# A change to a kernel

A Trainium2 kernel in Tile. Each change is traced through the code before it is run; then its result is given, and at the end why.

## The inputs

From the reference program:

~~~python
D_MODEL = 1024
BATCH = 1
SEQ = 256
DEPTH = 2
N_MIXERS = 2
ROPE_THETA = 500000.0
ROT_DIM = 16
Q_BLOCK = 128
NORM_EPS = 1e-6
NEG_INF = -1e30
DA_HEAD_DIM = 64
DA_V_DIM = 2 * DA_HEAD_DIM
DA_HEADS = D_MODEL // DA_V_DIM
NSA_HEAD_DIM = 64
NSA_HEADS = D_MODEL // NSA_HEAD_DIM
NSA_KV_GROUPS = 2
NSA_HEADS_PER_GROUP = NSA_HEADS // NSA_KV_GROUPS
NSA_CMP_BLOCK = 32
NSA_CMP_STRIDE = 16
NSA_CMP_HIDDEN = 4 * NSA_HEAD_DIM
NSA_SEL_BLOCK = 64
NSA_TOP_N = 16
NSA_WINDOW = 512
NSA_FORCE = 1e4
NSA_IN_DIM = NSA_HEADS * NSA_HEAD_DIM + 6 * NSA_KV_GROUPS * NSA_HEAD_DIM + 3 * NSA_HEADS
MOE_GROUPS = 4
MOE_EXPERTS_PER_GROUP = 8
MOE_EXPERTS = MOE_GROUPS * MOE_EXPERTS_PER_GROUP
MOE_TOP_K = 2
MOE_HIDDEN = D_MODEL // 4
HEAD_DIM = 64
D_MIX = D_MODEL
GROUP_W = D_MIX // 4
N_HEADS_A = GROUP_W // HEAD_DIM
N_HEADS_B = GROUP_W // HEAD_DIM
N_GROUPS_C = 4
N_GROUPS_D = 4
MOBA_BLOCK = 256
MOBA_TOPK = 3
QBLOCK = 128
ROPE_DIM = HEAD_DIM // 4
SGU_CHUNK = 128
D_FF = 2816
def setup_inputs(seed=0):
    out = dict(first_inputs(seed))
    for name, value in second_inputs(seed + 1).items():
        if name != "x":
            out[name + "_2"] = value
    return out
def setup_inputs(seed=0):
    import zlib
    import numpy as np
    out = dict(_drawn_inputs(seed))
    spreads = {}
    factors = {'diff_lambda': 7.032,
     'diff_subln_g': 4.088,
     'nsa_cmp_pos': 27.484,
     'nsa_cmp_b1': 31.457,
     'moe_b_group': 22.791,
     'moe_b_expert': 22.981,
     'b_forget_2': 64.0,
     'sgu_ln_g_2': 8.0,
     'sgu_ln_b_2': 31.315,
     'sgu_b_2': 3.593,
     'conv_b_2': 6.704,
     'pool_scale_2': 3.676}
    for name, (base, spread) in spreads.items():
        noise = np.random.default_rng([zlib.crc32(name.encode()), seed]).standard_normal(out[name].shape)
        drawn = base * np.exp(spread * noise) if base else spread * noise
        out[name] = __import__('jax').numpy.asarray(drawn.astype(out[name].dtype))
    for name, factor in factors.items():
        out[name] = (out[name] * factor).astype(out[name].dtype)
    return out
~~~

## The kernel

This version passes the check below. Parts that the changes do not touch are left out, as marked.

~~~python
import math
from contextlib import ExitStack
import numpy as np
import concourse.bass as bass
import concourse.tile as tile
from concourse import mybir
F32 = mybir.dt.float32
F32R = mybir.dt.float32r
BF16 = mybir.dt.bfloat16
I32 = mybir.dt.int32
U32 = mybir.dt.uint32
AF = mybir.ActivationFunctionType
OP = mybir.AluOpType
AX = mybir.AxisListType
PSUM = bass.MemoryType.PSUM
S = 256
D = 1024
KT = D // 128
# ... lines 19 to 23 left out
DFF = 2816
NE = 32
MAGIC = 12582912.0
RING, T1, T2 = 7, 9, 6
NSPLIT = 2
# ... lines 29 to 37 stand in the diff
                  ("ada_b1", 48), ("nsa_cmp_pos", 32), ("ln1_g_2", 16), ("ln1_b_2", 16), ("ln2_g_2", 16), (None, 256),
                  ("conv_b_2", 88), ("ln2_b_2", 16), ("final_g", 8), ("diff_subln_g", 1), ("nsa_cmp_b1", 4),
                  ("sgu_b_2", 8), (None, 384),
                  ("conv_w_2", 264), ("pool_scale_2", 4)):
    if _name is None:
# ... lines 43 to 47 left out
NS = 4
ND = NE - NS
# ... lines 50 to 54 left out
def _quad(rs, s=0):
    return [(32 * i, 32, r, s) for i, r in enumerate(rs)]
STATIC = [_pair(ND, ND + 1), _pair(ND + 2, ND + 3)]
PASSES = [_quad(range(8, 12)), _quad(range(12, 16)), _quad(range(24, 28)), _heavy(0), _pair(5, 6),
          _quad(range(16, 20)), _pair(3, 4), _heavy(1), _quad(range(20, 24)), [(0, 64, 2, 0), (64, 32, 2, 64), (96, 32, 7, 0)]]
REST = [[_heavy(0, 128), _heavy(1, 128), [(0, 64, 2, 96), (64, 32, 2, 160)]],
        [_pair(3, 4, 64), [(0, 32, 5, 64), (32, 32, 6, 64), (64, 32, 7, 32), (96, 32, 8, 32)],
         _quad(range(9, 13), 32), _quad(range(13, 15), 32)],
        [x for e in range(ND, NE) for x in (_heavy(e, 64), [(0, 64, e, 192)])]]
REST_RANKS = [(0, 3), (3, 15), (ND, NE)]
def shape_constants():
    p = np.arange(128)
    cf = np.zeros((128, C_END), np.float32)
    cf[:, C_ID:C_ID + 128] = np.eye(128)
    cf[:, C_NEG:C_NEG + 128] = np.where(p[None, :] > p[:, None], np.float32(NEG), 0)
    cf[:, C_UINC:C_UINC + 128] = p[:, None] <= p[None, :]
    inv_freq = (np.float32(500000.0) ** (-np.arange(0, 16, 2, dtype=np.float32) / np.float32(16))).astype(np.float32)
    pos = np.arange(S, dtype=np.float32)
    ang = pos[:, None] * inv_freq[None, :]
    cos, sin = np.cos(ang).astype(np.float32), np.sin(ang).astype(np.float32)
# ... lines 75 to 81 stand in the diff
    cf[:, C_KR:C_KR + 32] = np.where(e < NS, -16384 * (1 + e), 31 - e)
    cf[:, C_KC:C_KC + 64] = np.where(q % 32 < NS, -16384 * (1 + q % 32), 31 - q % 32)
    cf[:, C_EC] = p % 32
    cf[:, C_CAP:C_CAP + 32] = CAP
    cf[:, C_M8:C_M8 + 8] = p[:, None] % 8 == np.arange(8)[None, :]
    cf[:, C_G8:C_G8 + 240] = np.arange(240)[None, :] == 112 + p[:, None] // 8
    tq = p[:, None] + np.arange(2)[None, :] * 128
    n = np.arange(16)
    ok = (16 * n[None, None, :] + 31 <= tq[:, :, None]) & (n < 15)
    cf[:, C_CMPN:C_CMPN + 32] = np.where(ok, 0, np.float32(NEG)).reshape(128, 32)
    cf[:, C_CMPM:C_CMPM + 32] = ok.reshape(128, 32)
    cf[:, C_BLK:C_BLK + 8] = (p[:, None] // 16) == np.arange(8)[None, :]
    cf[:, C_LSEL:C_LSEL + 4] = (p[:, None] < 8) & (p[:, None] % 4 == np.arange(4)[None, :])
    t = np.arange(S)
    band = np.zeros((S, 4, S), np.float32)
    for g, win in enumerate(POOL_WINDOWS):
        cnt = np.minimum(t + 1, win).astype(np.float32)
        d = t[None, :] - t[:, None]
        band[:, g] = np.where((d >= 0) & (d < win), 1 / cnt[None, :], 0) - (d == 0)
    b = np.zeros((128, 4, 384), np.float32)
    b[:, :, :256] = band[:128]
    b[:, :, 256:] = band[128:, :, 128:]
    return {"const_f": cf, "const_band": b.reshape(128, 1536)}
def emit(tc, A, out, dbg=None):
# ... lines 106 to 108 left out
    with ctx:
        cons = ctx.enter_context(tc.tile_pool(name="cons", bufs=1))
        wp = ctx.enter_context(tc.tile_pool(name="wp", bufs=RING))
        sp = ctx.enter_context(tc.tile_pool(name="sp", bufs=2))
        hp = ctx.enter_context(tc.tile_pool(name="hp", bufs=8))
        tp = ctx.enter_context(tc.tile_pool(name="tp", bufs=2))
        ps = ctx.enter_context(tc.tile_pool(name="ps", bufs=4, space=PSUM))
        def con(shape, name, dt=F32):
            return cons.tile(shape, dt, name=name, tag=name)
        def heap(shape, name, dt=F32):
            return hp.tile(shape, dt, name=name, tag="heap")
        def tmp(shape, name, dt=F32, bufs=None):
            n = int(np.prod(shape[1:])) * (2 if dt == BF16 else 4)
            if n > 1024:
                assert n <= 2048, (name, n)
                return tp.tile(shape, dt, name=name, tag="t2k", bufs=T2)
            if n > 384:
                return tp.tile(shape, dt, name=name, tag="t1k", bufs=T1)
            return tp.tile(shape, dt, name=name, tag=name, bufs=bufs or 2)
        def bank(shape, name, tag="ps", dt=F32):
            return ps.tile(shape, dt, name=name, tag=tag, bufs=4)
# ... lines 130 to 132 left out
        mm = nc.tensor.matmul
        def copy(o, i, eng=0):
            if eng == 0:
                act(o, i, AF.Copy)
            else:
                dve.tensor_copy(o, i)
        vec = heap([128, N_VEC, 128], "vec")
        pool.memset(vec[:, 0, :], 0.0)
        pool.memset(vec[:, 1:, :], 0.0)
        cf = con([128, C_END], "cf")
        nc.sync.dma_start(cf, A["const_f"])
        xn = heap([128, 2, D], "xn")
        pi = con([128, 2], "posi", I32)
        lam = tmp([128, 4, 64], "lam")
        def vload(name, src, eng=nc.sync):
            r0 = VEC_ROWS[name]
            n = src.shape[0]
            while n:
                t, r = divmod(r0, 128)
                m = min(n, 128 - r)
                eng.dma_start(vec[r:r + m, t, :], src[src.shape[0] - n:src.shape[0] - n + m, :])
# ... lines 154 to 173 left out
        ident = cf[:, C_ID:C_ID + 128]
        identb = con([128, 128], "identb", BF16)
# ... lines 176 to 179 left out
        ustrb = con([128, 128], "ustrb", BF16)
        dve.tensor_sub(ustrb, uinc, ident)
        onesb = con([128, 128], "onesb", BF16)
        dve.memset(onesb, 1.0)
        ones = con([128, 1], "ones")
# ... lines 185 to 205 left out
        for k2 in range(KT // 2):
# ... lines 207 to 212 left out
        def wload(src, shape, name="w"):
# ... lines 214 to 225 left out
        def split(w, shape, n=NSPLIT, eng=(dve,) * 8):
# ... lines 227 to 247 left out
        def proj_nat(hh, hl, W, groups, evac, fill=None, fine=0):
            for c0, n in groups:
                for half in range(2):
                    w = wload(kp(W[512 * half:512 * half + 512, c0:c0 + n]), [128, 4, n])
                    fresh = fine > 0
                    wh, wl = first_split(w, [128, 4, n], fine == 1) if fresh else split(w, [128, 4, n])
                    fine -= 1
                    if half == 0:
                        pt = [bank([128, n], "pn", "acc") for _ in range(2)]
# ... lines 257 to 270 left out
        def proj_T(hh, hl, chunk, evac, take, korder=tuple(range(KT))):
            for j in range(4):
# ... lines 273 to 275 left out
                ps_ = [p[:, 0, :], p[:, 1, :] if j < 3 else bank([128, S], "pT", "acc")]
# ... lines 277 to 300 left out
        def ada(i, v):
            box = []
            def step(c):
# ... lines 304 to 314 left out
                row = tmp([128, 256], "adarow")
# ... lines 316 to 324 left out
        def preload(func, after):
            d = tmp([128, 1], "preload")
            act(d, after, func, scale=0.0, bias=ones)
        def moments(n, place, both=True):
            sums, seen = {}, []
            def add(eng, name, x):
# ... lines 331 to 365 left out
        def rsqrt(x, scale, eps, name="rt"):
            shape = list(x.shape)
# ... lines 368 to 385 left out
        def rows(*cols):
# ... lines 387 to 391 left out
        def affine(o, x, scale, bias, on_dve):
            if on_dve:
                dve.tensor_scalar(o, x, scale, bias, op0=OP.mult, op1=OP.add)
            else:
                act(o, x, AF.Identity, scale=scale, bias=bias)
# ... lines 397 to 430 left out
        def rope_tables():
# ... lines 432 to 441 left out
            c3 = math.floor((2 * math.pi - c1 - c2) * 2 ** 27) / 2 ** 27
# ... lines 443 to 459 left out
        def scores(qT, kz, tag):
            s1 = bank([128, 2, 256], "s1", tag)
            mm(s1, qT[:, 128:256], kz, start=True, stop=False, skip_group_check=True)
            s0 = bank([128, 2, 128], "s0", tag)
# ... lines 464 to 507 left out
        def diff_lambda():
# ... lines 509 to 512 left out
            le = tmp([128, 2], "lame")
# ... lines 514 to 517 left out
        def diff_attention(hh, hl, lamf, gate, fill, before_out):
# ... lines 519 to 540 left out
            def head_scores(h):
                s0, s1 = scores(qT[:, h, :], kz[h // 4][:, h % 4, :, :], "acc")
# ... lines 543 to 566 left out
            prev = None
            for h in range(8):
                cur = head_scores(h)
                if prev is not None:
                    head_out(h - 1, prev)
                prev = cur
# ... lines 573 to 593 left out
        def nsa_attention(hh, hl, gate, fill, before_out):
# ... lines 595 to 597 left out
            KZ = heap([128, 2, 2, S], "nkz")
            tc.keep_in_program_order(pool.memset(KZ, 0.0))
            XK = heap([128, 2, 1024], "ncx")
            X = XK[:, 0].rearrange("p (j m c) -> p j m c", j=2, m=16)
# ... lines 602 to 629 left out
            for j in range(2):
# ... lines 631 to 635 left out
                for g in range(2):
                    for half in range(2):
                        rows = slice(64 * half, 64 * half + 64)
# ... lines 639 to 693 left out
            gv = gt.rearrange("p b g h c -> p b (g h c)")
# ... lines 695 to 703 left out
            for b in range(2):
# ... lines 705 to 709 left out
                dve.tensor_add(sc, p.rearrange("p h g n -> p g h n"),
                               cf[:, None, None, C_CMPN + 16 * b:C_CMPN + 16 * b + 16].to_broadcast(bc))
                mx = tmp([128, 2, 8], "cmx")
                dve.tensor_reduce(mx, sc, axis=AX.X, op=OP.max)
                dve.tensor_sub(sc, sc, mx[:, :, :, None].to_broadcast(bc))
                act(sc, sc, AF.Exp)
                dve.tensor_mul(sc, sc, cf[:, None, None, C_CMPM + 16 * b:C_CMPM + 16 * b + 16].to_broadcast(bc))
                sm = tmp([128, 2, 8], "csm")
                dve.tensor_reduce(sm, sc, axis=AX.X, op=OP.add)
                dve.tensor_scalar(sm, sm, 1e-30, None, op0=OP.max)
                dve.reciprocal(sm, sm)
                dve.tensor_mul(sm, sm, gt[:, b, :, :, 0])
                dve.tensor_mul(sc, sc, sm[:, :, :, None].to_broadcast(bc))
                p2 = bank([128, 2, 128], "pct")
                for g in range(2):
                    nc.tensor.transpose(p2[:, g, :], sc[:, g].rearrange("p h n -> p (h n)"), ident)
                dve.tensor_copy(PcT[:, :, b * 128:(b + 1) * 128], p2)
            oh, ol = hilo(None, [128, 8, S], "no")
            def head_scores(h, g):
                s0, s1 = scores(qT[:, h, :], KZ[:, g], "acc")
                mask(s0, s1)
                p0, p1, r = softmax(s0, s1)
# ... lines 732 to 734 left out
            def pair_out(h, pp):
# ... lines 736 to 752 left out
                act(oh[:, h, :], po, AF.Copy)
                dve.tensor_sub(ol[:, h, :], po, oh[:, h, :])
            for h in range(8):
                pp = [head_scores(h, g) for g in range(2)]
                if h == 7:
                    preload(AF.Sqrt, pp[1][1][:, 1, 0:1])
# ... lines 759 to 769 left out
        def router_loads(i):
            wr[i] = con([128, KT, LG], "wr")
            br_[i] = con([128, LG], "br")
            pool.memset(wr[i], 0.0)
            pool.memset(br_[i], -3e38)
# ... lines 775 to 779 left out
            nc.sync.dma_start(br_[i][:, 8:LG], bass.AP(tensor=be.tensor, offset=be.offset, ap=[[0, 128], [1, 32]]))
        def top8(x, name):
            v = tmp([128, 2, 8], name + "v", bufs=1)
            j = tmp([128, 2, 8], name + "i", U32, bufs=1)
            for b in range(2):
# ... lines 785 to 793 stand in the diff
        def eload(w, name, i, e, eng, **kw):
            kt = 2 if name == "down" else KT
            w = w.rearrange("p (k f) -> p k f", k=kt)
            eng.dma_start(w, A["moe_w_" + name][i, e].rearrange("e (p k) f -> p (e k) f", k=kt), **kw)
            return w
        def static_loads(i):
            ring = slots("w", RING) + slots("heap", 3)
            keys = [(nm, e) for P in STATIC for nm in ("gate", "up") for _, _, e, _ in P]
            keys += [("down", e) for P in STATIC for _, _, e, _ in P]
            return ring, {(nm, r): eload(w, nm, i, slice(r - ND, r - ND + 1), nc.sync)
                          for w, (nm, r) in zip(ring, keys)}
        def router(i):
# ... lines 806 to 808 left out
            for c, v in ((0, a), (1, sh)):
                dve.tensor_mul(B8[:, :, c, :], v[:, :, None].to_broadcast([128, KT, 8]),
                               cf[:, None, C_M8:C_M8 + 8].to_broadcast([128, KT, 8]))
            pa = bank([128, 2, 8], "pa2")
            for k in range(KT):
                mm(pa, cf[:, C_G8 + 112 - 16 * k:C_G8 + 240 - 16 * k], B8[:, k], start=(k == 0), stop=(k == KT - 1))
            as2 = tmp([128, 2, 8], "as2", bufs=1)
            dve.tensor_copy(as2, pa)
            wra = tmp([128, KT, LG], "wra")
            dve.tensor_mul(wra, wr[i], a[:, :, None].to_broadcast([128, KT, LG]))
            pb = bank([128, LG], "plb")
            for k in range(KT):
                mm(pb, sh[:, k:k + 1].to_broadcast([128, 128]), wr[i][:, k, :], start=(k == 0), stop=(k == KT - 1))
            lgb = tmp([128, LG], "lgb", bufs=1)
            dve.tensor_add(lgb, pb, br_[i])
            box = []
            squares = moments(1, lambda: [(box[0][:, :, LG], False)])
            def take(k):
                if not box:
                    box.append(bank([128, 2, LG + 1], "plg"))
                pl = box[0]
                for b in range(2):
                    mm(pl[:, b, 0:LG], XT[:, k, 128 * b:128 * b + 128], wra[:, k, :], start=(k == 0 and b == 0),
                       stop=(k == KT - 1), skip_group_check=True)
                squares(k)
            return as2, lgb, box, take
        def moe(i, gate, prepared):
            as2, lgb, (pl,), _ = prepared
            ring, statics = static_loads(i)
            rt = rstd(pl[:, :, LG], EPS)
            lg = tmp([128, 2, LG], "lg", bufs=1)
            for b in range(2):
                dve.scalar_tensor_tensor(lg[:, b, :], pl[:, b, 0:LG], rt[:, b:b + 1], lgb, op0=OP.mult, op1=OP.add)
            hn = [heap([128, 2, D], f"hn{s}", F32R) for s in "hl"]
            xs = heap([128, 2, D], "xs")
            for b in range(2):
                for c in range(2):
                    p = bank([128, 512], "phn")
                    for q in range(4):
                        nc.tensor.transpose(p[:, q * 128:(q + 1) * 128], XT[:, 4 * c + q, b * 128:(b + 1) * 128], ident)
                    pv = p.rearrange("t (p k) -> t k p", k=KT)
                    hv, lv, xv = (x[:, b, :].rearrange("t (k p) -> t k p", k=KT)[:, :, 64 * c:64 * c + 64]
                                  for x in (*hn, xs))
# ... lines 852 to 876 stand in the diff
            mm(pq[:, 0:32], onesb[0:1, 0:64], keyb[:, 0:32], start=False, stop=True, skip_group_check=True)
            for b in range(2):
                mm(pq[:, 32:33], memb[:, b].rearrange("p c e -> p (c e)"), b32[:, 0:1], start=False, stop=False,
                   skip_group_check=True)
            mm(pq[:, 32:33], keyb[:, 32:96], onesb[0:1, 0:1], start=False, stop=True, skip_group_check=True)
            for b in range(2):
                mm(pq[:, 33:34], memb[:, b].rearrange("p c e -> p (c e)"), onesb[:, 0:1], start=False, stop=(b == 1),
# ... lines 884 to 889 left out
            dve.tensor_reduce(erank, krow, axis=AX.X, op=OP.add)
            Q2 = tmp([64, 64], "Q2", bufs=1)
            dve.tensor_scalar(Q2, cf[0:64, C_IB:C_IB + 64], erank, None, op0=OP.is_equal)
            pid = bank([1, 2, 32], "pid")
            mm(pid[:, 0, :], cf[0:64, C_EC:C_EC + 1], Q2[:, 0:32], start=True, stop=True, skip_group_check=True)
            mm(pid[:, 1, :], kcol[:, 1:2], Q2[:, 0:32], start=False, stop=True, skip_group_check=True)
            ids = tmp([1, 2, 32], "ids", I32, bufs=1)
            dve.tensor_copy(ids, pid)
            short = tmp([1, 32], "short", bufs=1)
            dve.tensor_sub(short, pid[:, 1, :], cf[0:1, C_CAP:C_CAP + 32])
            over = tmp([1, 4], "over", bufs=1)
            for c, (lo, hi) in enumerate([(0, NE)] + REST_RANKS):
                dve.tensor_reduce(over[:, c:c + 1], short[:, lo:hi], axis=AX.X, op=OP.max)
# ... lines 903 to 1011 stand in the diff
                return nc.values_load(ids[0:1, c, r:r + 1], engines=[engine], min_val=0, max_val=(NE - 1, S)[c],
                                      skip_runtime_bounds_check_because="a place in a permutation of the experts, or a"
                                      " number of tokens")
            slot = [0]
            ring_order = []
            def load(nm, r):
                if (nm, r) in statics:
                    return statics[nm, r]
                if slot[0] == 0:
                    new = slots("whi", 2) + slots("wlo", 2)
# ... lines 1022 to 1026 left out
                slot[0] += 1
                SP = mybir.EngineType.SP
                if r >= ND:
                    return eload(w, nm, i, slice(r - ND, r - ND + 1), nc.sync)
                kw = {"cond": reg(1, r, SP) > 0} if r >= COND else {}
                return eload(w, nm, i, bass.ds(reg(0, r, SP), 1), nc.sync, **kw)
# ... lines 1033 to 1046 stand in the diff
                    dve.memset(p, 0.0)
                w = [{r: load(nm, r) for r in experts(blocks)} for nm in ("gate", "up")]
                tiles = [id(x.tensor) for y in w for x in y.values()]
                assert len(set(tiles)) == len(tiles)
                for g in range(2):
                    for k in range(KT):
# ... lines 1053 to 1058 stand in the diff
                yl = tmp([128, 512], "yl", F32R)
                act(yh, p, AF.Copy)
                dve.tensor_sub(yl, p, yh)
                for mq in range(4):
                    m = 4 * dh + mq
                    c = slice(128 * mq, 128 * mq + 128)
                    mm(acc[m // 2][:, m % 2, :], yl[:, c], PT, start=(not started[0] and m % 2 == 0), stop=False,
                       skip_group_check=True)
                    mm(acc[m // 2][:, m % 2, :], yh[:, c], PT, start=False, stop=last, skip_group_check=True)
                started[0] = started[0] or dh == 1
            def hidden_T(a):
                pa = bank([128, 2, 128], "paT")
                for f in range(2):
                    nc.tensor.transpose(pa[:, f, :], a[:, f, :], ident)
# ... lines 1073 to 1075 left out
            def down(P, last):
                blocks, a, PT = P
                if last:
                    preload(AF.Sqrt, a[:, 0, 0:1])
                wd = {r: load("down", r) for r in experts(blocks)}
                aT = hidden_T(a)
                for dh in range(2):
                    p = bank([128, 512], "py")
                    if covered(blocks) < 128:
                        dve.memset(p, 0.0)
                    for f in range(2):
                        for row, M, r, s0 in blocks:
                            mm(p[row:row + M, :], aT[:, f, row:row + M], wd[r][:, f, 512 * dh:512 * dh + 512],
                               start=(f == 0), stop=(f == 1), skip_group_check=True)
                    scatter(p, dh, PT, last)
                    if last:
                        for m in range(4 * dh, 4 * dh + 4):
                            ev(m, acc[m // 2][:, m % 2, :])
# ... lines 1094 to 1100 stand in the diff
                    return eload(rest_w[0], nm, i, e, pool)
                p = bank([128, 2, 256], "pgu")
                if covered(blocks) < 128:
                    dve.memset(p, 0.0)
                for g, nm in enumerate(("gate", "up")):
                    for e in experts(blocks):
                        w = rload(nm, e)
                        for row, M, r, s0 in blocks:
                            for k in range(KT if r == e else 0):
                                mm(p[row:row + M, g, :], hg[:, k, row:row + M], w[:, k, :],
                                   start=(g == 0 and k == 0), stop=(k == KT - 1), skip_group_check=True)
                _, a, PT = glu(P, p)
                aT = hidden_T(a)
                py = [bank([128, 512], "py") for _ in range(2)]
                if covered(blocks) < 128:
                    for p in py:
                        dve.memset(p, 0.0)
                for e in experts(blocks):
                    w = rload("down", e)
                    for row, M, r, s0 in blocks:
                        for dh in range(2 if r == e else 0):
                            for f in range(2):
                                mm(py[dh][row:row + M, :], aT[:, f, row:row + M], w[:, f, 512 * dh:512 * dh + 512],
                                   start=(f == 0), stop=(f == 1), skip_group_check=True)
                for dh in range(2):
                    scatter(py[dh], dh, PT, False)
# ... lines 1127 to 1156 stand in the diff
            return rstd(p, EPS)
        def dump(name):
            if name in dbg:
                nc.sync.dma_start(dbg[name], XT)
        def ln_scale(p):
# ... lines 1162 to 1167 left out
            dve.scalar_tensor_tensor(mu, mu, -1.0, rt, op0=OP.mult, op1=OP.mult)
            return rt, mu
        def layer_norm(p, g, b):
            rt, mu = ln_scale(p)
            r, r1 = rows(rt), rows(mu)
            hh, hl = hilo(None, [128, KT, S], "f")
            for k in range(KT):
# ... lines 1175 to 1178 left out
                affine(x, x, g[:, k:k + 1], b[:, k:k + 1], k % 2)
                pool.tensor_sub(hl[:, k, :], x, hh[:, k, :])
            return hh, hl
        def last_norm():
            p, moment = ln_moments()
            on = heap([128, 2, D], "on")
            gb = heap([128, 2, D], "gb")
            for i, nm in enumerate(("ln2_g_2", "ln2_b_2")):
                bcast(gb[:, i, :], A[nm][DEPTH - 1], D)
            def take(k):
                moment(k)
                t = bank([128, 2, 128], "pon")
                for b in range(2):
                    nc.tensor.transpose(t[:, b, :], XT[:, k, b * 128:(b + 1) * 128], ident)
                copy(on[:, :, 128 * k:128 * k + 128], t, 0)
            def finish():
                rt, mu = ln_scale(p)
                for i in range(4):
                    b, c = i // 2, slice(512 * (i % 2), 512 * (i % 2) + 512)
                    x = on[:, b, c]
                    affine(x, x, rt[:, b:b + 1], mu[:, b:b + 1], False)
# ... lines 1200 to 1203 left out
        def add_scaled(m, p):
            dve.scalar_tensor_tensor(XT[:, m, :], XT[:, m, :], ALPHA, p, op0=OP.mult, op1=OP.add)
# ... lines 1206 to 1208 left out
        def second_small(l):
            bfc, lng, lnb = con([128, 4], "bfc"), con([128, 256], "lng"), con([128, 256], "lnb")
            swT, pwz = con([128, 4, 128], "swT"), con([128, 2, 128], "pwz")
# ... lines 1212 to 1221 left out
            def finish():
                p = bank([128, 4, 128], "psw")
                for g in range(4):
                    nc.tensor.transpose(p[:, g, :], sw[:, g, :], ident)
                dve.tensor_mul(swT, p, uinc[:, None, :].to_broadcast([128, 4, 128]))
            return finish
        def mixer(l, hh, hl, rt=None):
            W = A["w_in_2"][l]
            bfc, lng, lnb, swT, pwz = second[l]
            qk2 = heap([128, 2, 2, 512], "mqk")
            qk, qkb = qk2[:, 0], qk2[:, 1]
            vq = heap([128, 2048], "mvq")
# ... lines 1234 to 1300 left out
            def gating():
                gu = gz[:, :, 0:256]
                v = gz[:, :, 256:512].rearrange("p b (g c) -> p b g c", c=64)
                b4 = [128, 2, 4, 64]
# ... lines 1305 to 1327 left out
                pt = bank([128, 2, S], "ptr")
# ... lines 1329 to 1353 left out
            def pair_scores(j):
                s0, s1 = scores(qT[:, j, :], kz[:, j, :, :], "ps")
# ... lines 1356 to 1382 left out
            prev = pair_scores(0)
# ... lines 1384 to 1389 left out
            for j in range(1, 4):
                cur = pair_scores(j)
                pair_out(j - 1, prev)
                prev = cur
# ... lines 1394 to 1400 left out
        def ffn(l, hh, hl):
# ... lines 1402 to 1412 left out
            def up(j):
                W = []
                for side in range(2):
                    c0 = DFF * side + 256 * j
                    w = wload(kp(Wu[:, c0:c0 + 256]), [128, KT, 256])
                    W.append((first_split(w, [128, KT, 256], side == 1) if j == 0 else split(w, [128, KT, 256])) + (bank([128, 2, S], "pup"),))
                sides = [(k, side) for side in range(2) for k in range(KT)]
                for parts, order in ([(0, 1), sorted(sides)], [(2,), sides]) if j == 0 else ([(0, 1, 2), sides],):
                    for k, side in order:
                        wh, wl, p = W[side]
                        for m in range(2):
                            c = slice(m * 128, m * 128 + 128)
                            mm3(p[:, m, :], wh[:, k, c], wl[:, k, c], hh[:, k, :], hl[:, k, :], k == 0 and m == 0,
                                k == KT - 1, parts)
                u = [[conv(W[side][2][:, m, :], (DFF * side) // 128 + 2 * j + m, f"cv{side}{m}") for m in range(2)]
                     for side in range(2)]
                ah = tmp([128, 2, S], "fah", F32R)
                al = tmp([128, 2, S], "fal", F32R)
                for m in range(2):
                    act(u[0][m], u[0][m], AF.Silu)
                    dve.tensor_mul(u[0][m], u[0][m], u[1][m])
                    act(ah[:, m, :], u[0][m], AF.Copy)
                    dve.tensor_sub(al[:, m, :], u[0][m], ah[:, m, :])
                if j == NJ - 1:
                    preload(AF.Sqrt, al[:, 1, 0:1])
                return ah, al
            def down(j, P, take=None):
                ah, al = P
                w = wload(kp(Wd[256 * j:256 * j + 256, :]), [128, 2, D])
                wh, wl = split(w, [128, 2, D], eng=(pool, dve) if take else (dve, dve))
                ms = (0, 2, 4, 6, 1, 3, 5, 7)
                order = [(f, m) for m in ms for f in range(2)] if take else [(f, m) for f in range(2) for m in range(KT)]
                for f, m in order:
                    c = slice(128 * m, 128 * m + 128)
                    mm3(acc[m // 2][:, m % 2, :], wh[:, f, c], wl[:, f, c], ah[:, f, :], al[:, f, :],
                        j == 0 and f == 0 and m % 2 == 0, bool(take) and f == 1)
                    if take and f == 1:
                        add_scaled(m, acc[m // 2][:, m % 2, :])
                        if m:
                            take(ms[ms.index(m) - 1])
            prev = None
            for j in range(NJ):
                cur = up(j)
                if prev is not None:
                    down(j - 1, prev)
                prev = cur
# ... lines 1459 to 1521 left out
        for k2 in range(KT // 2):
# ... lines 1523 to 1554 left out
~~~

## The check

Each version is built for the chip and then run in the instruction-level simulator with its race detector on. The run must end, and the outputs must be finite and agree with the reference within bounds. A version can fail by a data race, a semaphore race, a deadlock, NaN or inf, wrong values, a read of memory that it has not written, or a refusal by the build. The simulator fills memory that was never written with NaN and refuses most reads of bytes that still belong to an earlier tile. Tile gives a tile its slot at its first write; tiles of one tag take their slots in the order in which the code first writes them, while other ready work may be reordered; a deadlock over slots is found when the kernel is built.

## Change 1, to the kernel above

~~~diff
--- before.py
+++ after.py
@@ -29,9 +29,10 @@
 LG = 40
 TAIL = 9
 COND = 16
+IFAT = 7
 POOL_WINDOWS = (2, 4, 8, 16)
 C_ID, C_NEG, C_UINC, C_CS, C_INVF, C_IOTA, C_CMPN, C_CMPM, C_BLK, C_LSEL, C_IB, C_KR, C_KC, C_EC, C_CAP, C_M8, C_G8, C_END = \
-    np.cumsum([0, 128, 128, 128, 64, 8, 256, 32, 32, 8, 4, 64, 32, 64, 1, 32, 8, 240]).tolist()
+    np.cumsum([0, 128, 128, 128, 64, 8, 257, 32, 32, 8, 4, 64, 32, 64, 1, 32, 8, 240]).tolist()
 VEC_ROWS = {}
 _row = 0
 for _name, _n in (("c", 8), ("ada_b0", 48), ("norm_g", 32), (None, 128),
@@ -75,7 +76,7 @@
     cs = np.stack([np.concatenate([cos, cos], 1), np.concatenate([-sin, sin], 1)], 1)
     cf[:, C_CS:C_CS + 64] = cs.reshape(2, 128, 32).transpose(1, 0, 2).reshape(128, 64)
     cf[:, C_INVF:C_INVF + 8] = inv_freq
-    cf[:, C_IOTA:C_IOTA + 256] = np.arange(256)
+    cf[:, C_IOTA:C_IOTA + 257] = np.arange(257)
     q = np.arange(64)
     cf[:, C_IB:C_IB + 64] = np.where(p[:, None] // 32 == q[None, :] // 32, q[None, :] % 32, -1)
     e = np.arange(32)
@@ -785,9 +786,7 @@
                 dve.max(v[:, b, :], x[:, b, :])
             for b in range(2):
                 dve.max_index(j[:, b, :], v[:, b, :], x[:, b, :])
-            f = tmp([128, 2, 8], name + "f", bufs=1)
-            dve.tensor_copy(f, j)
-            return v, f
+            return v, j
         def slots(tag, n):
             return [{"w": wp, "whi": sp, "wlo": sp, "heap": hp}[tag].tile([128, 2048], F32, name="ew", tag=tag)
                     for _ in range(n)]
@@ -852,25 +851,28 @@
                     act(xv, pv, AF.Copy, scale=rt[:, b:b + 1])
                     act(hv, xv, AF.Copy)
                     pool.tensor_sub(lv, xv, hv)
-            iota = cf[:, C_IOTA:C_IOTA + 256]
-            gv, gf = top8(lg[:, :, 0:8], "tg")
+            iota = cf[:, C_IOTA:C_IOTA + 257]
+            gv, gi = top8(lg[:, :, 0:8], "tg")
             other = tmp([128, 2, 4], "other", bufs=1)
-            for b in range(2):
-                dve.tensor_scalar(other[:, b, :], iota[:, 0:4], gf[:, b, 0:1], -3e38, op0=OP.not_equal, op1=OP.mult)
+            dve.tensor_tensor(other, iota[:, None, 0:4].to_broadcast([128, 2, 4]), gi[:, :, 0:1].to_broadcast([128, 2, 4]),
+                              op=OP.not_equal)
             le = tmp([128, 2, 32], "le", bufs=1)
             b4 = [128, 2, 4, 8]
-            dve.tensor_add(le.rearrange("p b (g e) -> p b g e", e=8),
-                           lg[:, :, 8:LG].rearrange("p b (g e) -> p b g e", e=8),
-                           other[:, :, :, None].to_broadcast(b4))
-            ev_, ef = top8(le, "te")
-            o1 = tmp([128, 2, 32], "o1", bufs=1)
-            memb = tmp([128, 2, 2, 32], "memb", BF16, bufs=1)
-            for b in range(2):
-                dve.tensor_scalar(o1[:, b, :], iota[:, 0:32], ef[:, b, 0:1], None, op0=OP.is_equal)
-            for c in range(2):
-                for b in range(2):
-                    dve.scalar_tensor_tensor(memb[:, b, c, :], iota[:, 0:32], ef[:, b, 1:2], o1[:, b, :],
-                                             op0=OP.is_equal, op1=OP.add)
+            dve.scalar_tensor_tensor(le.rearrange("p b (g e) -> p b g e", e=8), other[:, :, :, None].to_broadcast(b4), -3e38,
+                                     lg[:, :, 8:LG].rearrange("p b (g e) -> p b g e", e=8), op0=OP.mult, op1=OP.add)
+            ev_, ei = top8(le, "te")
+            b4 = [128, 2, 2, 32]
+            o12 = tmp(b4, "o12", bufs=1)
+            dve.tensor_tensor(o12, iota[:, None, None, 0:32].to_broadcast(b4), ei[:, :, 0:2, None].to_broadcast(b4),
+                              op=OP.is_equal)
+            memb = tmp(b4, "memb", BF16, bufs=1)
+            dve.tensor_add(memb, o12[:, :, 0:1, :].to_broadcast(b4), o12[:, :, 1:2, :].to_broadcast(b4))
+            pr = bank([128, 2, 32], "prank")
+            mm(pr[:, 0, :], ustrb, memb[:, 0, 0, :], start=True, stop=True, skip_group_check=True)
+            mm(pr[:, 1, :], onesb, memb[:, 0, 0, :], start=False, stop=False, skip_group_check=True)
+            mm(pr[:, 1, :], ustrb, memb[:, 1, 0, :], start=False, stop=True, skip_group_check=True)
+            rc = tmp(b4, "rc", bufs=1)
+            dve.scalar_tensor_tensor(rc[:, :, 0, :], pr, 1.0, memb[:, :, 0, :], op0=OP.add, op1=OP.mult)
             pq = bank([64, 40], "pcnt")
             for b in range(2):
                 mm(pq[:, 0:32], b32, memb[:, b, 0, :], start=(b == 0), stop=False, skip_group_check=True)
@@ -903,109 +905,114 @@
             overi = tmp([1, 4], "overi", I32, bufs=1)
             dve.tensor_scalar(over, over, 0.0, None, op0=OP.max)
             dve.tensor_copy(overi, over)
-            pr = bank([128, 2, 32], "prank")
-            mm(pr[:, 0, :], ustrb, memb[:, 0, 0, :], start=True, stop=True, skip_group_check=True)
-            mm(pr[:, 1, :], onesb, memb[:, 0, 0, :], start=False, stop=False, skip_group_check=True)
-            mm(pr[:, 1, :], ustrb, memb[:, 1, 0, :], start=False, stop=True, skip_group_check=True)
-            rc = tmp([128, 2, 2, 32], "rc", bufs=1)
-            dve.scalar_tensor_tensor(rc[:, :, 0, :], pr, 1.0, memb[:, :, 0, :], op0=OP.add, op1=OP.mult)
-            dve.tensor_scalar(rc[:, :, 0, :], rc[:, :, 0, :], -1.0, None, op0=OP.add)
             def covered(blocks):
                 return max(row + M for row, M, _, _ in blocks)
-            def one_hot(passes, Pb=None):
-                n = 128 * len(passes)
-                if Pb is None:
-                    Pb = tmp([128, 2, 256], "Pb", BF16)
+            rk = []
+            def one_hot(passes):
+                Pr = tmp([128, 2, 256], "Pr", F32R)
+                Pb = tmp([128, 2, 256], "Pb", BF16)
                 for i, blocks in enumerate(passes):
                     if covered(blocks) < 128:
-                        dve.memset(Pb[:, :, 128 * i + covered(blocks):128 * i + 128], 0.0)
-                    for row, M, r, s0 in blocks:
-                        for b in range(2):
-                            place = rk[:, b, r:r + 1] if Pb is not Pbs else rc[:, b, 0, r - ND:r - ND + 1]
-                            dve.tensor_scalar(Pb[:, b, 128 * i + row:128 * i + row + M], iota[:, s0:s0 + M], place, None,
-                                              op0=OP.is_equal)
-                Pr = tmp([128, 2, 256], "Pr", F32R)
-                act(Pr[:, :, 0:n], Pb[:, :, 0:n], AF.Copy)
+                        dve.memset(Pr[:, :, 128 * i + covered(blocks):128 * i + 128].bitcast(F32), 0.0)
+                    j = 0
+                    while j < len(blocks):
+                        row, M, r, s0 = blocks[j]
+                        n = 1
+                        while j + n < len(blocks) and blocks[j + n][1:] == (M, r + n, s0):
+                            n += 1
+                        place = rk[0][:, :, r:r + n] if rk else rc[:, :, 0, r - ND:r - ND + n]
+                        shape = [128, 2, n, M]
+                        dve.tensor_tensor(Pr[:, :, 128 * i + row:128 * i + row + n * M].rearrange("p b (r m) -> p b r m", m=M),
+                                          iota[:, None, None, 1 + s0:1 + s0 + M].to_broadcast(shape),
+                                          place[:, :, :, None].to_broadcast(shape), op=OP.is_equal)
+                        j += n
+                n = slice(0, 128 * len(passes))
+                act(Pb[:, :, n], Pr[:, :, n], AF.Copy)
                 return passes, Pb, Pr
-            def gather(hot, hg=None):
+            def gather(hot, hg=None, fresh=False):
                 passes, Pb, Pr = hot
                 n = 128 * len(passes)
-                if hg is None:
-                    hg = heap([128, KT, 256], "hg")
+                hg = hg or heap([128, KT, 256], "hg")
+                def place(p, k, part):
+                    for b in range(2):
+                        mm(p[:, k % 2, 0:n], hn[part][:, b, k * 128:(k + 1) * 128], Pr[:, b, 0:n],
+                           start=(b == 0 and part == 0 and k % 2 == 0), stop=(b == 1 and part == 1), skip_group_check=True)
+                ps_ = {}
+                for k2 in range(KT // 2 if fresh else 0):
+                    ps_[k2] = bank([128, 2, 256], "pg")
+                    for kk in range(2):
+                        place(ps_[k2], 2 * k2 + kk, 0)
                 for k2 in range(KT // 2):
-                    p = bank([128, 2, 256], "pg")
-                    for kk in range(2):
-                        k = 2 * k2 + kk
-                        for b in range(2):
-                            for part in range(2):
-                                mm(p[:, kk, 0:n], hn[part][:, b, k * 128:(k + 1) * 128], Pr[:, b, 0:n],
-                                   start=(b == 0 and part == 0), stop=(b == 1 and part == 1), skip_group_check=True)
-                    for kk in range(2):
-                        k = 2 * k2 + kk
-                        affine(hg[:, k, 0:n], p[:, kk, 0:n], as2[:, 0, k:k + 1], as2[:, 1, k:k + 1], kk == 1)
+                    p = ps_[k2] if fresh else bank([128, 2, 256], "pg")
+                    for k in range(2 * k2, 2 * k2 + 2):
+                        for part in range(1 if fresh else 0, 2):
+                            place(p, k, part)
+                    for k in range(2 * k2, 2 * k2 + 2):
+                        affine(hg[:, k, 0:n], p[:, k % 2, 0:n], as2[:, 0, k:k + 1], as2[:, 1, k:k + 1], k % 2 == 1)
                 return passes, Pb, hg
-            def weights(gathered):
+            def weights(i, blocks, Pb):
+                p = bank([128, 2, 128], "pPT", dt=BF16)
+                for b in range(2):
+                    nc.tensor.transpose(p[:, b, :], Pb[:, b, 128 * i:128 * i + 128], identb)
+                t = tmp([128, S], "PT", F32R)
+                act(t, p.rearrange("p b s -> p (b s)"), AF.Copy)
+                p = bank([128, 3], "pcw")
+                if covered(blocks) < 128:
+                    dve.memset(p, 0.0)
+                for b in range(2):
+                    for row, M, r, s0 in blocks:
+                        mm(p[row:row + M, :], Pb[:, b, 128 * i + row:128 * i + row + M], c3[0][:, b, r, :],
+                           start=(b == 0), stop=(b == 1), skip_group_check=True)
+                cws = tmp([128, 1], "cws", bufs=4)
+                dve.tensor_reduce(cws, p, axis=AX.X, op=OP.add)
+                return t, cws
+            def passes_of(gathered):
                 passes, Pb, hg = gathered
                 res = []
                 for i, blocks in enumerate(passes):
-                    rows = slice(128 * i, 128 * i + 128)
-                    p = bank([128, 2, 128], "pPT", dt=BF16)
-                    for b in range(2):
-                        nc.tensor.transpose(p[:, b, :], Pb[:, b, rows], identb)
-                    t = tmp([128, S], "PT", F32R)
-                    act(t, p.rearrange("p b s -> p (b s)"), AF.Copy)
-                    p = bank([128, 3], "pcw")
-                    if covered(blocks) < 128:
-                        dve.memset(p, 0.0)
-                    for b in range(2):
-                        for row, M, r, s0 in blocks:
-                            mm(p[row:row + M, :], Pb[:, b, 128 * i + row:128 * i + row + M], c3[:, b, r, :],
-                               start=(b == 0), stop=(b == 1), skip_group_check=True)
-                    cws = tmp([128, 1], "cws", bufs=4)
-                    dve.tensor_reduce(cws, p, axis=AX.X, op=OP.add)
-                    res.append((blocks, hg[:, :, rows], t, cws))
+                    w = (lambda i=i, blocks=blocks: weights(i, blocks, Pb)) if blocks in STATIC else \
+                        (lambda w=weights(i, blocks, Pb): w)
+                    res.append((blocks, hg[:, :, 128 * i:128 * i + 128], w))
                 return res
-            Pbs = con([128, 2, 256], "Pbs", BF16)
-            P = gather(one_hot(STATIC, Pbs))
-            eg = tmp([128, 2, 8], "eg", bufs=1)
-            dve.tensor_sub(eg, lg[:, :, 0:8], gv[:, :, 0:1].to_broadcast([128, 2, 8]))
-            act(eg, eg, AF.Exp)
-            pt = tmp([128, 2], "ptop", bufs=1)
-            dve.tensor_reduce(pt, eg[:, :, 0:4], axis=AX.X, op=OP.add)
-            dve.reciprocal(pt, pt)
-            e2 = tmp([128, 2], "e2", bufs=1)
-            dve.tensor_sub(e2, ev_[:, :, 1], ev_[:, :, 0])
-            act(e2, e2, AF.Exp)
-            den = tmp([128, 2], "den", bufs=1)
-            dve.tensor_scalar(den, e2, 1.0, None, op0=OP.add)
-            dve.reciprocal(den, den)
-            wt = tmp([128, 2, 2], "wt", bufs=1)
-            dve.tensor_mul(wt[:, 0, :], den, pt)
-            dve.tensor_mul(wt[:, 1, :], wt[:, 0, :], e2)
-            o2 = tmp([128, 2, 32], "o2", bufs=1)
-            dve.tensor_sub(o2, memb[:, :, 0, :], o1)
-            for b in range(2):
-                dve.tensor_scalar(o1[:, b, :], o1[:, b, :], wt[:, 0, b:b + 1], None, op0=OP.mult)
-                dve.scalar_tensor_tensor(rc[:, b, 1, :], o2[:, b, :], wt[:, 1, b:b + 1], o1[:, b, :], op0=OP.mult,
-                                         op1=OP.add)
-            prT = bank([64, 2, 128], "prcT")
-            for b in range(2):
-                nc.tensor.transpose(prT[:, b, :], rc[:, b].rearrange("p c e -> p (c e)"), ident)
-            rcT = tmp([64, 2, 128], "rcT")
-            act(rcT, prT, AF.Copy)
-            prs = bank([128, 2, 2, 32], "prs")
-            for b in range(2):
-                mm(prs[:, b].rearrange("p c e -> p (c e)"), rcT[:, b, :], Q2, start=True, stop=True,
-                   skip_group_check=True)
-            rk = tmp([128, 2, 32], "rk", bufs=1)
-            dve.tensor_copy(rk, prs[:, :, 0, :])
-            c3 = tmp([128, 2, 32, 3], "c3", BF16, bufs=1)
-            rem = tmp([128, 2, 32], "rem", bufs=1)
-            dve.tensor_copy(rem, prs[:, :, 1, :])
-            for c in range(3):
-                dve.tensor_copy(c3[:, :, :, c], rem)
-                if c < 2:
-                    dve.tensor_sub(rem, rem, c3[:, :, :, c])
+            P = passes_of(gather(one_hot(STATIC), fresh=True))
+            c3 = []
+            def ordered():
+                eg = tmp([128, 2, 8], "eg", bufs=1)
+                dve.tensor_sub(eg, lg[:, :, 0:8], gv[:, :, 0:1].to_broadcast([128, 2, 8]))
+                act(eg, eg, AF.Exp)
+                pt = tmp([128, 2], "ptop", bufs=1)
+                dve.tensor_reduce(pt, eg[:, :, 0:4], axis=AX.X, op=OP.add)
+                dve.reciprocal(pt, pt)
+                e2 = tmp([128, 2], "e2", bufs=1)
+                dve.tensor_sub(e2, ev_[:, :, 1], ev_[:, :, 0])
+                act(e2, e2, AF.Exp)
+                den = tmp([128, 2], "den", bufs=1)
+                dve.tensor_scalar(den, e2, 1.0, None, op0=OP.add)
+                dve.reciprocal(den, den)
+                wt = tmp([128, 2, 2], "wt", bufs=1)
+                dve.tensor_mul(wt[:, :, 0], den, pt)
+                dve.tensor_mul(wt[:, :, 1], wt[:, :, 0], e2)
+                preload(AF.Silu, e2[:, 0:1])
+                dve.tensor_mul(o12, o12, wt[:, :, :, None].to_broadcast([128, 2, 2, 32]))
+                dve.tensor_add(rc[:, :, 1, :], o12[:, :, 0, :], o12[:, :, 1, :])
+                prT = bank([64, 2, 128], "prcT")
+                for b in range(2):
+                    nc.tensor.transpose(prT[:, b, :], rc[:, b].rearrange("p c e -> p (c e)"), ident)
+                rcT = tmp([64, 2, 128], "rcT")
+                act(rcT, prT, AF.Copy)
+                prs = bank([128, 2, 2, 32], "prs")
+                for b in range(2):
+                    mm(prs[:, b].rearrange("p c e -> p (c e)"), rcT[:, b, :], Q2, start=True, stop=True,
+                       skip_group_check=True)
+                rk.append(tmp([128, 2, 32], "rk", bufs=1))
+                dve.tensor_copy(rk[0], prs[:, :, 0, :])
+                c3.append(tmp([128, 2, 32, 3], "c3", BF16, bufs=1))
+                rem = tmp([128, 2, 32], "rem", bufs=1)
+                dve.tensor_copy(rem, prs[:, :, 1, :])
+                for c in range(3):
+                    dve.tensor_copy(c3[0][:, :, :, c], rem)
+                    if c < 2:
+                        dve.tensor_sub(rem, rem, c3[0][:, :, :, c])
             acc = [bank([128, 2, S], "acc", "acc") for _ in range(4)]
             started = [False]
             def reg(c, r, engine):
@@ -1033,14 +1040,15 @@
             def experts(blocks):
                 return list(dict.fromkeys(b[2] for b in blocks))
             def glu(P, p):
-                blocks, hg, PT, cws = P
+                blocks, _, weighed = P
+                PT, cws = weighed()
                 sg = tmp([128, 256], "sg")
                 act(sg, p[:, 0, :], AF.Silu)
                 a = tmp([128, 2, 128], "aa")
                 dve.scalar_tensor_tensor(a.rearrange("r f p -> r p f"), sg.rearrange("r (p f) -> r p f", f=2), cws,
                                          p[:, 1, :].rearrange("r (p f) -> r p f", f=2), op0=OP.mult, op1=OP.mult)
                 return blocks, a, PT
-            def up(P):
+            def up(P, between=None):
                 blocks, hg = P[:2]
                 p = bank([128, 2, 256], "pgu")
                 if covered(blocks) < 128:
@@ -1053,6 +1061,8 @@
                         for row, M, r, s0 in blocks:
                             mm(p[row:row + M, g, :], hg[:, k, row:row + M], w[g][r][:, k, :],
                                start=(g == 0 and k == 0), stop=(k == KT - 1), skip_group_check=True)
+                if between:
+                    between()
                 return glu(P, p)
             def scatter(p, dh, PT, last):
                 yh = tmp([128, 512], "yh", F32R)
@@ -1094,7 +1104,7 @@
                         for m in range(4 * dh, 4 * dh + 4):
                             take(m)
             def rest(blocks):
-                P = weights(gather(one_hot([blocks]), rest_hg))[0]
+                P = passes_of(gather(one_hot([blocks]), rest_hg))[0]
                 hg = P[1]
                 def rload(nm, r):
                     e = slice(r - ND, r - ND + 1) if r >= ND else bass.ds(reg(0, r, mybir.EngineType.Pool), 1)
@@ -1127,30 +1137,29 @@
             def flag(c):
                 return nc.values_load(overi[0:1, c:c + 1], min_val=0, max_val=S,
                                       skip_runtime_bounds_check_because="a number of tokens")
-            rest_hg = heap([128, KT, 256], "hg")
-            rest_w = slots("heap", 1)
             for m2 in range(4):
                 mm(acc[m2], identb, ustrb[:, 0:1].to_broadcast([128, 512]), start=True, stop=False,
                    skip_group_check=True)
             started[0] = True
-            with tc.If(flag(0) > 0):
-                for c, group in enumerate(REST):
-                    with tc.If(flag(c + 1) > 0):
-                        for blocks in group:
-                            rest(blocks)
             todo = STATIC + PASSES
-            preload(AF.Silu, ones)
-            P = weights(P)
             prev = None
             for j in range(len(todo)):
                 if len(P) == 1 and j + 1 < len(todo):
                     hot = one_hot(todo[j + 1:j + 3])
-                cur = up(P.pop(0))
+                cur = up(P.pop(0), None if j else ordered)
                 if not P and j + 1 < len(todo):
-                    P = weights(gather(hot))
+                    P = passes_of(gather(hot))
                 if prev is not None:
                     down(prev, False)
                 prev = cur
+                if j == IFAT:
+                    rest_hg = heap([128, KT, 256], "hg")
+                    rest_w = slots("heap", 1)
+                    with tc.If(flag(0) > 0):
+                        for c, group in enumerate(REST):
+                            with tc.If(flag(c + 1) > 0):
+                                for blocks in group:
+                                    rest(blocks)
             ev = add_gated(gate)
             p, take = rms_moments()
             down(prev, True)
~~~

### Trace

1. The hunks in order.
 - Constants: `IFAT = 7`; the iota field grows from 256 to 257 columns, so later `C_` offsets move by one.
 - `shape_constants`: iota is filled with `np.arange(257)`.
 - `top8`: returns the U32 index tile `j`; the F32 copy is gone.
 - Routing head: `other`, `le`, `o12` and `memb` are rewritten as broadcasts; `pr` and `rc` move ahead of `pq`, and `rc` loses its -1.
 - `one_hot`, `gather`, `weights`, `passes_of`: `Pr` is written by VectorE and `Pb` copied from it; `Pbs` goes; static gathers open four `ps` banks; static weights become lazy.
 - `ordered()`: the weight and `rk`/`c3` code becomes a callback.
 - `glu`, `up`: call `weighed()` and `between`.
 - `rest`: a rename. Main loop: the `If` and the `rest_hg`, `rest_w` slots move to j == 7.

2. Do offsets and ranges agree after 257? Every `C_` offset comes from the one cumsum, and `cf` is `con([128, C_END])`. The largest slice is `iota[:, None, None, 1 + s0:1 + s0 + M]`. REST blocks with s0=192, M=64 give 193:257. If `_heavy(0, 128)` means M=128 at s0=128 (its definition is left out), that is 129:257, also inside.

3. Does dropping the -1 keep the match? `rc[:, :, 0, :]` is `(pr + 1) * memb`: rank+1 for members, 0 otherwise. The comparison runs from iota 1+s0, so rank s0 hits column 0 of the block. Non-members hold 0, and no slice contains 0. `rk` carries the same numbers through `Q2`, a one-hot selection, so 0 and rank+1 survive the reorder.

4. Are the U32 operands legal? `dve.tensor_tensor(other, iota..., gi...)` mixes F32 and U32 streams. The Trainium skill's VectorE page says the engine computes in FP32 and converts integer operands, exactly below 2^24; these indices are at most 31. `max_index` writes both halves of `j` before these reads.
 `le` is `other * -3e38 + lg`: 1 for a foreign group gives about -3e38, 0 leaves lg. That is the old arithmetic. Shapes are [128,2,4,8]; each operand folds to at most two free steps (`other` 8 by 8 broadcast, `lg` 2 by 32). The Trainium skill does not state a dimension limit for this instruction.

5. `o12[p,b,c,e]` marks the first and second choice. `memb` sums c=0 and c=1, broadcast over both c positions, as 0/1 in BF16. The old code also wrote the same sum in both positions. In `ordered`, `wt[:, :, 0]` and `wt[:, :, 1]` follow the same b,c order as `o12`, so `rc[:, :, 1, :]` is w0·o1 + w1·o2.

6. `one_hot(STATIC)` runs with `rk` empty. First trip: `_pair(ND, ND+1)` gives rows 0 and 64 with M=64; the merge finds n=2, `place = rc[:, :, 0, 0:2]`, and the output 0:128 is viewed as (2,64). Second trip: `rc` columns 2:4, output 128:256. Middle: `range(8, 12)` gives n=4, M=32, `rk[0][:, :, 8:12]`. Last: (0,64,2,0), (64,32,2,64), (96,32,7,0) do not merge and write 64, 32 and 32 columns. Thus all 128 are written.
 With less coverage, as `_quad(range(13, 15), 32)` at 64, columns 64:128 are zeroed by the bitcast memset. The copy to `Pb` and the matmuls stop at n columns, so nothing unwritten is read.

7. Do the written-bits survive the new start flags? In `place`, start holds for b=0, part=0 and even k. Each `pg` tile is [128,2,256] F32, exactly one 2 KiB bank, and every output has 128 rows. The PSUM page says `first_mm` clears the whole bank over the quadrants written.
 For k=0: b=0 starts, b=1 adds. For k=1: the bits of columns 256:512 are clear, so b=0 overwrites and b=1 adds. In the fresh case part 0 covers both k, then part 1 adds onto set bits and never starts. The non-fresh order is k, part, b, with the even k's start first. The last pair, k=6 and 7, behaves the same.

8. Can four `pg` banks at once lock tag `ps` (bufs 4)? They follow `pr`, `pq` and `pid` in write order. `pr` is released by the `rc` write, `pq` by the counting code (partly left out), `pid` by `ids` and `short`; none needs a `pg`. Each `pg` then needs only `hn[1]` and `as2`, written earlier, before its two affines free it. In `up` for j=0 the banks are `pgu`, `prT`, `prs`, `pPT`, then `pcw`, a fifth; `prT` frees once `rcT` is copied, independent of `pgu`. No cycle.

9. Are `rk` and `c3` set before use? At j=0 `len(P)` is 2, so no `one_hot` runs. `up` calls `ordered` before `glu`, and `glu` calls `weighed()`, which reads `c3[0]`. At j=1 `one_hot(todo[2:4])` finds `rk` filled. Non-static weights are evaluated in `passes_of` after that. The lambdas bind i and blocks by default arguments.

10. Slots of `t1k` (9). `o12` and `rc` are 512 bytes each, so they join it; so does the static `Pb` at 1024. Through j=0: `o12`, `rc`, `Pb`, `rcT`, `PT`, `sg`, `aa` are seven. At j=1 come `Pb`, `PT`, `sg`, `aa`, then two `PT`; by then `o12`, `rc` and `rcT` have finished their readers in `ordered`. After `down(0)` the live ones are few.
 At the `If`: `PT` and `aa` of pass 7, and `PT` of passes 8 and 9, cross it: four. Inside, `Pb`, `PT`, `sg`, `aa` and at most one transposed hidden tile (lines left out) make five, total nine even if all lived together; `Pb` is free before `sg`. `cws` has 4 with two held and one used inside.

11. Heap slots (8) at j=7. The hg for passes 8 and 9 is gathered before the `If`. Live: three static weight tiles, two `hn`, that hg, `rest_hg`, `rest_w`: eight. The hg of passes 6 and 7 ends with pass 7's matmuls, already emitted. Before the change the static hg stood in that place, again eight.

12. Does moving the `If` disturb `acc`? Each `acc` bank is opened by `mm(acc[m2], identb, ustrb[:, 0:1]...)`, whose column is zero, with start=True over all 512 columns; `started[0] = True` follows. The scatters in the `If` therefore only add, between `down(6)` and `down(7)`, and `last` comes after the loop. `overi` and `ids` are written long before. `rest` reads `hn`, still held for later gathers.

13. Operand legality of `Pr`: F32R written by VectorE holds 0 or 1, exact. All VectorE operands start at partition 0, so the quadrant hang warning does not apply. `hg = hg or heap(...)` tests a tile's truth only for `rest_hg`; nothing printed makes it false.

14. Weighing: no fault followed to an end. The riskiest new access is the static matmul into `pcw` reading `c3[0]`, closed by `between()` standing before `return glu(P, p)`; next is the odd-k accumulation, closed by the bank-wide clear of the even-k start. Residual doubt lies with unseen dimension or F32R checks in the builder. The forecast is that the version passes.

Verdict before the run: it passes the check (chance of passing: 80 in 100).

### Result

The version deadlocked.

~~~text
DeadlockException: Deadlock detected!
Tile lf_c_16166 (needed by I-16167, InstMemset from kernel.py::1298) is waiting for a slot of tag 'lf_c' (without tag= or offset=, a tile's tag is its name) of pool 'tp' (bufs=1); all of that tag's slots are held by lf_c_12853.
Tile pwz_14053 (needed by I-14054, InstMemset from kernel.py::1222) is waiting for a slot of tag 'pwz' (without tag= or offset=, a tile's tag is its name) of pool 'cons' (bufs=1); all of that tag's slots are held by pwz_1493.
Tile Pb_3453 (needed by I-3443, BassTileConditionalBlock from kernel.py::1158) is waiting for a slot of tag 't1k' of pool 'tp' (bufs=9); only 4 of that tag's slots are held (by PT_3010, PT_3368, PT_3380, aa_3318), but this control-flow block can't start until as many are free as its body uses.
Tile w_6358 (needed by I-6359, InstDMACopy from kernel.py::216) is waiting for a slot of tag 'w' (without tag= or offset=, a tile's tag is its name) of pool 'wp' (bufs=7); all of that tag's slots are held by ew_1908, ew_1909, ew_1910, ew_1911, ew_1912, ew_1913, ew_1914.
Tile bfc_14049 (needed by I-14055, InstDMACopy from kernel.py::1217) is waiting for a slot of tag 'bfc' (without tag= or offset=, a tile's tag is its name) of pool 'cons' (bufs=1); all of that tag's slots are held by bfc_1489.
Tile lng_14050 (needed by I-14056, InstDMACopy from kernel.py::1217) is waiting for a slot of tag 'lng' (without tag= or offset=, a tile's tag is its name) of pool 'cons' (bufs=1); all of that tag's slots are held by lng_1490.
Tile lnb_14051 (needed by I-14057, InstDMACopy from kernel.py::1217) is waiting for a slot of tag 'lnb' (without tag= or offset=, a tile's tag is its name) of pool 'cons' (bufs=1); all of that tag's slots are held by lnb_1491.
If the tiles on a line above must be live at the same time, raise bufs= for their tag or give some of them another tag.
  line 1560, in kernel: with tile.TileContext(nc) as tc:
~~~

## Trying a fix

The message's `Pb_3453` line shows the outer `If` waiting on `t1k`: 9 slots, 4 held by `PT_3010`, `PT_3368`, `PT_3380` and `aa_3318`. Only 5 are free, fewer than the body uses. At j == 7, `cur` still needs its `aa` and `PT` for `down`, and `passes_of(gather(hot))` has written the `PT`s of passes 8 and 9. Their readers follow the block, which cannot start. Step 10 counted one `rest` alone; the body holds several, whose tiles may overlap. The other lines name later work. The moved `if j == IFAT:` sets this off. The repair must leave no `t1k` tile, nor any `cws`, crossing the block: finish both pending `down`s first, then make the next one-hots. Raising `T1` would need unseen space.

~~~diff
--- before.py
+++ after.py
@@ -1145,13 +1145,11 @@
             prev = None
             for j in range(len(todo)):
-                if len(P) == 1 and j + 1 < len(todo):
+                if len(P) == 1 and j + 1 < len(todo) and j != IFAT:
                     hot = one_hot(todo[j + 1:j + 3])
                 cur = up(P.pop(0), None if j else ordered)
-                if not P and j + 1 < len(todo):
-                    P = passes_of(gather(hot))
-                if prev is not None:
+                if j == IFAT:
                     down(prev, False)
-                prev = cur
-                if j == IFAT:
+                    down(cur, False)
+                    prev = cur = None
                     rest_hg = heap([128, KT, 256], "hg")
                     rest_w = slots("heap", 1)
@@ -1161,4 +1159,10 @@
                                 for blocks in group:
                                     rest(blocks)
+                    hot = one_hot(todo[j + 1:j + 3])
+                if not P and j + 1 < len(todo):
+                    P = passes_of(gather(hot))
+                if prev is not None:
+                    down(prev, False)
+                prev = cur
             ev = add_gated(gate)
             p, take = rms_moments()
~~~

All four named holders now end before the block or are first written after it, so all 9 `t1k` slots can be free, as they could when the `If` stood before the loop. No `cws` or `Pr` crosses either, and the heap holds one tile less there. The new risk is the changed order of weight loads around pass 7, whose ring lines are left out; a fault hidden by the deadlock, in values or builder checks, weighs more. Chance of passing: 77 in 100.

The patched version passed the check.

The run confirms that the wait on `t1k` is gone and that the new load order around pass 7 passes; it was not run on a chip. It does not show how many slots the body reserves, so it does not show that all four holders had to be out of the way, as the plan's "must leave no `t1k` tile" says. The patch cures the fault for the check and keeps the `If` in the loop. It gives up the order in which `up` of pass 8 stands before `down` of pass 7, and the preparing of passes 8 and 9 before the block. Raising `T1` instead was not tried. The hunks were tested only together.

## Why change 1 failed

The deciding rule comes from the message: for `t1k`, this control-flow block can't start until as many slots are free as its body uses. An `If` is scheduled as one unit, so a tile written before it and read after it keeps its slot through it. The readers cannot go first here: `down` of pass 7 takes a bank of tag `ps` for `paT`, and the body's banks of that tag come earlier in the code. The block waits for the slots, and their readers wait for the block. Before the change the `If` stood ahead of `P = weights(P)` and of any `up`, and the static `Pbs` lay in `cons`.

On a chip. The build stops while the instructions are being ordered, so no program exists and nothing reaches a chip.

The trace in hindsight. Step 10 went wrong. It found the four crossing tiles correctly, then wrote that the body's tiles "make five, total nine even if all lived together; `Pb` is free before `sg`". That assumed the block can start with only the peak of one `rest` call free.

REST holds 3 + 4 + 8 = 15 passes. Each `rest` writes `Pb`, `PT`, `sg` and `aa`, all 1024 bytes and so `t1k`: at least 60 tiles, which nine slots must serve in turn in the passing versions too, so the body does reuse slots. The exact reservation is not printed; the message shows only that it exceeds the five that step 10 gave it. The step's count for `cws`, with "one used inside", rests on the same assumption, and no line of the message names `cws`.

Step 14 then forecast that the version passes, which the build refuted. Step 11's three live static weight tiles rest on slot-reuse lines left out; the message names no heap wait.

To carry over. When a change moves a Tile conditional block, list per tag the tiles written before it whose last reader comes after it, and require the remaining slots to cover all that the whole body reserves, not the peak of one pass.
